# A change to a kernel

A Trainium2 kernel in raw Bass. Each change is traced through the code before it is run; then its result is given, and at the end why.

## The inputs

From the reference program:

~~~python
D_MODEL = 2048
BATCH = 1
SEQ = 256
DEPTH = 2
N_A_LAYERS = DEPTH // 2
N_B_LAYERS = DEPTH - N_A_LAYERS
SSM_EXPAND = 2
D_INNER = SSM_EXPAND * D_MODEL
SSM_HEADDIM = 64
N_SSM_HEADS = D_INNER // SSM_HEADDIM
N_SSM_GROUPS = 8
HEADS_PER_GROUP = N_SSM_HEADS // N_SSM_GROUPS
D_STATE = 128
CONV_W = 4
SSD_CHUNK = 128
GN = N_SSM_GROUPS * D_STATE
CONV_DIM = D_INNER + 2 * GN
D_IN_PROJ = D_INNER + CONV_DIM + N_SSM_HEADS
HEAD_DIM = 64
N_Q_HEADS = D_MODEL // HEAD_DIM
N_KV_HEADS = 8
Q_PER_KV = N_Q_HEADS // N_KV_HEADS
WINDOW = 128
KV_WIDTH = N_KV_HEADS * HEAD_DIM
ROPE_THETA = 10000.0
ATTN_SCALE = 1.0 / math.sqrt(HEAD_DIM)
D_FF = 4 * D_MODEL
DEEPNORM_ALPHA = (2.0 * DEPTH) ** 0.25
DEEPNORM_BETA = (8.0 * DEPTH) ** -0.25
LN_EPS = 1e-5
RMS_EPS = 1e-5
kernel_name = 'yoco_ssd_swa_sink_hybrid'
_drawn_inputs = setup_inputs
def setup_inputs(seed: int = 0) -> dict:
    key = jax.random.key(seed)
    ks = jax.random.split(key, 20)
    f32 = jnp.float32
    nrm = lambda k, shape, scale: jax.random.normal(k, shape, f32) * scale
    x = jax.random.normal(ks[0], (BATCH, SEQ, D_MODEL), f32)
    a_w_in = nrm(ks[1], (N_A_LAYERS, D_MODEL, D_IN_PROJ), D_MODEL ** -0.5)
    a_conv_w = nrm(ks[2], (N_A_LAYERS, CONV_W, CONV_DIM), CONV_W ** -0.5)
    a_conv_b = nrm(ks[3], (N_A_LAYERS, CONV_DIM), 0.02)
    dt0 = jnp.exp(jax.random.uniform(ks[4], (N_A_LAYERS, N_SSM_HEADS), f32,
                                     math.log(1e-3), math.log(1e-1)))
    a_dt_bias = dt0 + jnp.log(-jnp.expm1(-dt0))
    a_A_log = jnp.log(jax.random.uniform(ks[5], (N_A_LAYERS, N_SSM_HEADS), f32, 1.0, 16.0))
    a_D = 1.0 + nrm(ks[6], (N_A_LAYERS, N_SSM_HEADS), 0.1)
    a_norm_w = 1.0 + nrm(ks[7], (N_A_LAYERS, D_INNER), 0.02)
    a_w_out = nrm(ks[8], (N_A_LAYERS, D_INNER, D_MODEL), DEEPNORM_BETA * D_INNER ** -0.5)
    kv_w = jnp.concatenate([
        nrm(ks[9], (D_MODEL, KV_WIDTH), D_MODEL ** -0.5),
        nrm(ks[10], (D_MODEL, KV_WIDTH), DEEPNORM_BETA * D_MODEL ** -0.5)], axis=1)
    b_w_q = nrm(ks[11], (N_B_LAYERS, D_MODEL, N_Q_HEADS * HEAD_DIM), D_MODEL ** -0.5)
    b_sinks = nrm(ks[12], (N_B_LAYERS, N_Q_HEADS), 0.5)
    b_w_o = nrm(ks[13], (N_B_LAYERS, N_Q_HEADS * HEAD_DIM, D_MODEL),
                DEEPNORM_BETA * (N_Q_HEADS * HEAD_DIM) ** -0.5)
    mlp_w1 = nrm(ks[14], (DEPTH, D_MODEL, D_FF), DEEPNORM_BETA * D_MODEL ** -0.5)
    mlp_w2 = nrm(ks[15], (DEPTH, D_FF, D_MODEL), DEEPNORM_BETA * D_FF ** -0.5)
    ln_g = 1.0 + nrm(ks[16], (DEPTH, 2, D_MODEL), 0.02)
    ln_b = nrm(ks[17], (DEPTH, 2, D_MODEL), 0.02)
    return {'x': x, 'a_w_in': a_w_in, 'a_conv_w': a_conv_w, 'a_conv_b': a_conv_b,
            'a_dt_bias': a_dt_bias, 'a_A_log': a_A_log, 'a_D': a_D, 'a_norm_w': a_norm_w,
            'a_w_out': a_w_out, 'kv_w': kv_w, 'b_w_q': b_w_q, 'b_sinks': b_sinks,
            'b_w_o': b_w_o, 'mlp_w1': mlp_w1, 'mlp_w2': mlp_w2, 'ln_g': ln_g, 'ln_b': ln_b}
def setup_inputs(seed=0):
    import zlib
    import numpy as np
    out = dict(_drawn_inputs(seed))
    spreads = {}
    factors = {'a_conv_b': 6.149, 'a_norm_w': 23.728, 'b_sinks': 29.712}
    for name, (base, spread) in spreads.items():
        noise = np.random.default_rng([zlib.crc32(name.encode()), seed]).standard_normal(out[name].shape)
        drawn = base * np.exp(spread * noise) if base else spread * noise
        out[name] = __import__('jax').numpy.asarray(drawn.astype(out[name].dtype))
    for name, factor in factors.items():
        out[name] = (out[name] * factor).astype(out[name].dtype)
    return out
~~~

## The kernel

This version passes the check below. Parts that the changes do not touch are left out, as marked.

~~~python
from collections import defaultdict
from contextlib import contextmanager
import numpy as np
import concourse.bass as bass
from concourse import mybir
F32 = mybir.dt.float32
F32R = mybir.dt.float32r
ACT = mybir.ActivationFunctionType
ALU = mybir.AluOpType
AX = mybir.AxisListType
P = 128
T = 256
NH = T // P
D = 2048
KT = D // P
DI = 4096
NG = 8
GH = 8
HD = 64
GW = GH * HD
DS = 128
NHD = NG * GH
# ... lines 23 to 26 left out
BLK = 512
# ... lines 28 to 30 left out
NEG = -1.0e30
COL_Z, COL_XS, COL_B, COL_C, COL_DT = 0, DI, 2 * DI, 2 * DI + NG * DS, 2 * DI + 2 * NG * DS
CH = 1024
RAW = 4
RING = 8
# ... lines 36 to 42 stand in the diff
        self.eng, self.by_dma = eng, by_dma
        self.n = defaultdict(int)
        self.base = defaultdict(int)
    def step(self, sem):
        return 16 if sem in self.by_dma else 1
    def up(self, sem):
        self.n[sem] += 1
        return self.step(sem)
    def now(self, sem, back=0):
        return (self.base[sem] + (self.n[sem] - back)) * self.step(sem)
    def next(self, sem, k=1):
        self.n[sem] += k
        return self.now(sem)
# ... lines 56 to 58 left out
    def loop(self, times, before, times_of):
        start = dict(self.n)
        per = {sem: times_of * (n - before.get(sem, 0)) for sem, n in start.items()}
        with self.eng.Fori(0, times) as i:
            for sem, k in per.items():
                if k:
                    self.base[sem] = i * k
            yield i
        for sem, n in self.n.items():
            assert n - start.get(sem, 0) == per.get(sem, 0), (sem, n - start.get(sem, 0), per.get(sem, 0))
        for sem, k in per.items():
            self.base[sem] = 0
            self.n[sem] = start[sem] + k * times
def build(nc, t, out):
# ... lines 73 to 78 left out
    cross_out = nc.alloc_semaphore("cross_out")
    dve_step = nc.alloc_semaphore("dve_step")
    pool_step = nc.alloc_semaphore("pool_step")
    selection_ready = nc.alloc_semaphore("selection_ready")
    heads_selected = nc.alloc_semaphore("heads_selected")
    nab_ready = nc.alloc_semaphore("nab_ready")
    uexp_ready = nc.alloc_semaphore("uexp_ready")
# ... lines 86 to 91 stand in the diff
    z_tanh_done = nc.alloc_semaphore("z_tanh_done")
    xdt_ready = nc.alloc_semaphore("xdt_ready")
    m_ready = nc.alloc_semaphore("m_ready")
    y_ready = nc.alloc_semaphore("y_ready")
    y_squared = nc.alloc_semaphore("y_squared")
# ... lines 97 to 111 left out
    full = [nc.alloc_semaphore(f"full{b}") for b in range(8)]
    free = [nc.alloc_semaphore(f"free{b}") for b in range(8)]
# ... lines 114 to 125 left out
    at = [(nc.sbuf_base + 31) // 32 * 32]
    def place(name, shape, dt=F32, offset=None):
        size = int(np.prod(shape[1:])) * 4
        if offset is None:
            offset = at[0]
            at[0] += (size + 31) // 32 * 32
        return nc.alloc_sbuf_tensor_at(name, shape, dt, offset=offset)
    raw = place("raw", [P, RAW, CH])
    whi = place("whi", [P, RING, CH], F32R)
    wlo = place("wlo", [P, RING, CH], F32R)
    actA = place("actA", [P, KT, 2, T], F32R)
    y_at = at[0]
    actB = place("actB", [P, KT, 2, T], F32R)
    yT = place("yT", [P, DI // P, T], F32, y_at)
    res_at = at[0]
# ... lines 141 to 153 stand in the diff
    lng = place("lng", [P, 4, KT])
    lnb = place("lnb", [P, 4, KT])
    dt = place("dt", [P, NH, NHD])
    te = place("te", [P, NHD])
    ecs = place("ecs", [P, NHD])
    Dsk = place("Dsk", [P, NHD])
    cosb = place("cosb", [P, NH, 32])
    sinb = place("sinb", [P, NH, 32])
    sink = place("sink", [P, 32])
    small = place("small", [P, 112])
    scr = (at[0] + 31) // 32 * 32
    space = nc.sbuf_usable_end - scr
    def region(start, limit):
        pos = [start]
        def put(name, shape, dtype=F32):
            x = place(name, shape, dtype, pos[0])
            pos[0] += (int(np.prod(shape[1:])) * 4 + 31) // 32 * 32
            assert pos[0] <= limit, (name, pos[0] - limit)
            return x
        return put
    end = nc.sbuf_usable_end
    put = region(res_at, res_at + NH * D * 4)
    em = put("em", [P, NH, GH * P])
    xdt = put("xdt", [P, NH, GW])
    xD = put("xD", [P, NH, GW])
    xin = place("xin", [P, NH, D], F32, res_at)
# ... lines 180 to 186 stand in the diff
    zs = put("zs", [P, NH, GW])
    xde = put("xde", [P, GW])
    bcb = put("bcb", [P, 3, P])
    st = put("st", [P, GW])
    put = region(y_at, y_at + KT * 2 * T * 4)
    kst = put("kst", [P, K_END])
# ... lines 193 to 195 left out
    dtb = put("dtb", [P, NHD])
    alg = put("alg", [P, NHD])
    eA = put("eA", [P, NHD])
# ... lines 199 to 205 stand in the diff
    gb = place("gb", [P, 2, D], F32, scr)
    put = region(scr + 2 * D * 4, end)
    mcross = put("mcross", [P, 2, T])
    fb = put("fb", [P, 2, T])
    fsq = put("fsq", [P, 2, T])
    hf = put("hf", [P, 2, BLK])
    put = region(scr + 2 * D * 4, end)
    ropeA = put("ropeA", [P, BLK])
    ropeB = put("ropeB", [P, BLK])
# ... lines 215 to 225 stand in the diff
    mvb = small[:, 10:14].rearrange("p (c k) -> p c k", c=2)
    bst = small[:, 16:64].rearrange("p (c k) -> p c k", c=2)
    mx, mm_, nm, sb_, es, rs, den, rinv = [small[:, 64 + 4 * i:68 + 4 * i] for i in range(8)]
    def column_chunk(w, r, c, n=BLK):
        rows = CH // n * P
        return w[bass.ds(r, rows), bass.ds(c, n)].rearrange("(k p) n -> p k n", p=P)
    def group_chunks(g, first=False):
        cols = [COL_B + g * DS, COL_C + g * DS] + [COL_XS + g * GW + i * P for i in range(4)]
        if first:
            cols.insert(2, COL_DT - NHD)
# ... lines 236 to 250 left out
    with block:
        @block.sync
        def _(e):
# ... lines 254 to 284 left out
            before = dict(C.n)
# ... lines 286 to 292 left out
            def mlp(layer):
                before = dict(C.n)
# ... lines 295 to 314 left out
        def _(e):
# ... lines 316 to 326 left out
            def row_tile(b, act, ready={}, inside={}):
# ... lines 328 to 330 left out
                for h in range(2):
                    s = chunk()
                    for k in range(8):
# ... lines 334 to 341 left out
                        last = e.matmul(ps[:, b, T:2 * T], wlo[:, s, w], act[:, kt, 0, :],
                                        start=False, stop=(kt == KT - 1))
                    last.then_inc(w_used, C.up(w_used))
            def column_chunk_products(b0, act, c, ready=0):
# ... lines 346 to 348 left out
                for k in range(2):
                    kt = 2 * c + k
                    w = slice(k * BLK, (k + 1) * BLK)
                    for h in range(NH):
# ... lines 353 to 355 left out
                        last = e.matmul(ps[:, b0 + h, :], act[:, kt, 1, tk], whi[:, s, w], start=False,
# ... lines 357 to 368 left out
            def column_block_by_halves(b0, act, ready=((), ()), after=((), ())):
                slots = []
                for h in range(NH):
                    fill(b0 + h)
                    tk = slice(h * P, (h + 1) * P)
                    for c in range(8):
# ... lines 375 to 378 left out
                        for k in range(2):
# ... lines 380 to 384 left out
                            last = e.matmul(ps[:, b0 + h, :], act[:, kt, 1, tk], hi_w, start=False, stop=(kt == KT - 1))
# ... lines 386 to 396 left out
            def transposes(b, tiles, counted=True):
                fill(b, counted)
                for i, x in enumerate(tiles):
                    last = e.transpose(ps[:, b, i * P:(i + 1) * P], x, ident[:, :])
                last.then_inc(full[b], C.up(full[b]))
# ... lines 402 to 406 left out
            def vector_transposes():
                e.wait_ge(vectors_in, C.next(vectors_in, 6))
                fill(6)
                for k in range(5):
                    last = e.transpose(ps[:, 6, k * 48:(k + 1) * 48], vst[0:48, k, :], ident[0:48, 0:48])
                last = e.transpose(ps[:, 6, 240:272], nst[0:32, :], ident[0:32, 0:32])
                last.then_inc(full[6], C.up(full[6]))
                fill(7)
                for k in range(2):
                    last = e.transpose(ps[:, 7, k * 64:(k + 1) * 64], gst[0:64, k, :], ident[0:64, 0:64])
                last.then_inc(full[7], C.up(full[7]))
# ... lines 418 to 423 left out
            def dt_sums():
# ... lines 425 to 427 left out
                for c in range(NH):
                    last = e.matmul(ps[:, 4, c * NHD:(c + 1) * NHD], kst[:, K_TRI:K_TRI + P],
                                    dv[:, 11, c * NHD:(c + 1) * NHD], start=True, stop=True)
                last.then_inc(full[4], C.up(full[4]))
                fill(5)
                e.matmul(ps[:, 5, 0:NHD], kst[:, K_STRI:K_STRI + P], dv[:, 11, 0:NHD],
# ... lines 434 to 440 stand in the diff
                    transposes(4 + c, [xT[:, par, 2 + i, c * P:(c + 1) * P] for i in range(4)])
                fill(6)
                e.transpose(ps[:, 6, 0:P], xT[:, par, 0, 0:P], ident[:, :])
                for c in range(NH):
                    tk = slice(c * P, (c + 1) * P)
                    last = e.matmul(ps[:, 6, (1 + c) * P:(2 + c) * P], xT[:, par, 0, tk], xT[:, par, 1, tk],
                                    start=True, stop=True)
# ... lines 448 to 465 stand in the diff
                e.wait_ge(m_ready, C.next(m_ready))
                fill(b)
                for h in range(GH):
                    last = e.matmul(ps[:, b, h * HD:(h + 1) * HD], em[:, c, h * P:(h + 1) * P],
                                    xdt[:, c, h * HD:(h + 1) * HD], start=True, stop=True)
                last.then_inc(full[b], C.up(full[b]))
            def s4():
                e.wait_ge(xdt_ready, C.next(xdt_ready))
                fill(4)
                e.matmul(ps[:, 4, :], bcb[:, 0, :], xde[:, :], start=True, stop=True).then_inc(full[4], C.up(full[4]))
                intra(0, 5)
            def s5(par):
# ... lines 478 to 480 left out
                e.matmul(ps[:, 6, :], xT[:, par, 1, P:T], st[:, :], start=True, stop=True).then_inc(
# ... lines 482 to 510 left out
            before = dict(C.n)
# ... lines 512 to 529 left out
            def mlp(by_halves):
# ... lines 531 to 533 left out
                before = dict(C.n)
# ... lines 535 to 551 left out
            def scores(b, c, j):
                kv = 2 * b + j
                if c == 0:
# ... lines 555 to 557 left out
                    for i in range(4):
                        last = e.matmul(ps[:, 4, i * P:(i + 1) * P], qT[:, i, 0:P], kz[:, kv, 0:P],
# ... lines 560 to 562 left out
                for half in range(2):
# ... lines 564 to 567 left out
                    for i in range(2):
                        last = e.matmul(ps[:, 4 + half, i * T:(i + 1) * T], qT[:, 2 * half + i, P:T], kz[:, kv, :],
# ... lines 570 to 579 left out
            def values(b, c, j):
# ... lines 581 to 584 left out
                for i in range(4):
                    for kc in range(1 + c):
                        last = e.matmul(ps[:, 6, i * HD:(i + 1) * HD], pT[:, (1 + c) * i + kc, :],
# ... lines 588 to 619 left out
            for b in range(QB):
                b0 = 2 * ((b + 1) % 2)
# ... lines 622 to 638 left out
        def _(e):
            C = Counts(e, by_dma)
            C.n[w_used] = -1
            def split_weights():
                i = C.n[w_hi_done]
                if i < TOTAL:
                    s, r = i % RING, i % RAW
                    e.wait_ge(loaded[r], C.next(loaded[r]))
                    e.activation(whi[:, s, :], raw[:, r, :], ACT.Copy).then_inc(w_hi_done, C.up(w_hi_done))
# ... lines 648 to 652 left out
            def products():
                e.wait_ge(w_used, C.now(w_used))
            def hi(dst, src):
                e.activation(dst, src, ACT.Copy).then_inc(act_hi_done, C.up(act_hi_done))
# ... lines 657 to 664 left out
            x_hi(1)
            split_weights()
            x_hi(2)
            x_hi(3)
            for _ in range(LEAD - 1):
                split_weights()
            C.n[full[6]] += 1
            C.n[full[7]] += 1
# ... lines 673 to 681 stand in the diff
            def dt_cross():
                products()
                e.activation(dth[:, 0, :], ps[:, 4, T:2 * T], ACT.Copy).then_inc(cross_out, C.up(cross_out))
            def dt_exp():
                C.n[full[5]] += 1
                e.wait_ge(nab_ready, C.next(nab_ready))
                e.activation(dv[:, 2, :], dv[:, 1, :], ACT.Exp).then_inc(uexp_ready, C.up(uexp_ready))
            def dt_decays():
                e.wait_ge(cs_ready, C.next(cs_ready))
                e.activation(ecs[:, :], dv[:, 9, NHD:2 * NHD], ACT.Exp)
                e.wait_ge(full[5], C.next(full[5]))
# ... lines 693 to 704 stand in the diff
            def z_tanh():
                products()
                for c in range(NH):
# ... lines 708 to 716 stand in the diff
                    e.activation(em[:, c, hh * BLK:(hh + 1) * BLK], ps[:, b, :], ACT.Exp).then_inc(free[b], C.up(free[b]))
            def a4():
                e.wait_ge(full[4], C.next(full[4], 2))
                e.activation(st[:, :], ps[:, 4, :], ACT.Copy).then_inc(free[4], C.up(free[4]))
                C.n[full[4]] += 1
            def square(c):
                e.wait_ge(y_ready, C.next(y_ready))
                e.activation(em[:, c, 0:GW], yb[:, c, :], ACT.Square, accum_out=ss[:, c:c + 1]).then_inc(
                    y_squared, C.up(y_squared))
                if c:
                    C.n[full[6]] += 1
                    C.n[full[7]] += 1
            def scale_y():
                e.wait_ge(rstd_ready, C.next(rstd_ready))
                for c in range(NH):
                    e.activation(xdt[:, c, :], yb[:, c, :], ACT.Copy, scale=rstd[:, c:c + 1]).then_inc(
                        y_normed, C.up(y_normed))
            def first_group():
# ... lines 735 to 737 left out
                cross(0)
# ... lines 739 to 811 left out
            before = dict(C.n)
# ... lines 813 to 843 left out
            def affine(l, h, g, buf):
# ... lines 845 to 847 left out
                for i in range(4):
                    kt = 4 * g + i
                    last = e.activation(buf[:, 1, i * P:(i + 1) * P], ps[:, bank, i * P:(i + 1) * P], ACT.Identity,
                                        bias=lnb[:, l, kt:kt + 1], scale=lng[:, l, kt:kt + 1])
                last.then_inc(act_affine, C.up(act_affine))
# ... lines 853 to 860 left out
            def norm(l, buf, taken=6):
# ... lines 862 to 865 left out
                for h in range(NH):
# ... lines 867 to 874 left out
                    affine_of_dve(h, 3, buf)
# ... lines 876 to 881 left out
                hi(actB[:, i, 0, :], fsq[:, i % 2, :])
            def mlp_slab(taken=0):
# ... lines 884 to 896 stand in the diff
                before = dict(C.n)
                mlp_slab()
                with C.loop(2, before, 1):
                    mlp_slab()
                mlp_slab(taken)
            for b, k in FULLS[0].items():
# ... lines 903 to 907 left out
            def kz_out():
                for h in range(NH):
                    e.wait_ge(full[6 + h], C.next(full[6 + h]))
                    for j in range(2):
                        rows = slice(j * HD, (j + 1) * HD)
                        last = e.activation(kz[rows, :, h * P:(h + 1) * P].rearrange("p (t j) n -> p t j n", j=2)[:, :, j, :],
                                            tiles(6 + h)[rows, :, :], ACT.Copy)
                    last.then_inc(free[6 + h], C.up(free[6 + h]))
            def qT_out():
                for h in range(NH):
                    e.wait_ge(full[6 + h], C.next(full[6 + h]))
                    e.activation(qT[:, :, h * P:(h + 1) * P], tiles(6 + h), ACT.Copy).then_inc(
                        free[6 + h], C.up(free[6 + h]))
            def exps(c):
# ... lines 922 to 932 left out
                e.activation(es[:, :], sb_[:, :], ACT.Exp).then_inc(exps_ready, C.up(exps_ready))
# ... lines 934 to 975 left out
        def _(e):
            C = Counts(e, by_dma)
            C.n[w_used] = -1
            def split_weights():
                i = C.n[w_split]
                if i < TOTAL:
                    s, r = i % RING, i % RAW
                    e.wait_ge(w_hi_done, C.next(w_hi_done))
                    e.tensor_tensor(wlo[:, s, :], raw[:, r, :], whi[:, s, :].bitcast(F32), ALU.subtract).then_inc(
# ... lines 985 to 988 left out
            def products():
                e.wait_ge(w_used, C.now(w_used))
            def lo(dst, src, hi_part, done=act_split):
                e.wait_ge(act_hi_done, C.next(act_hi_done))
                e.tensor_tensor(dst, src, hi_part.bitcast(F32), ALU.subtract).then_inc(done, C.up(done))
            def tiles(b):
                return ps[:, b, :].rearrange("p (t n) -> p t n", n=P)
            def heads(x, n=GH):
                return x.rearrange("p (h d) -> p h d", h=n)
            def per_head(x, g):
                return x[:, bass.ds(g * GH, GH)].unsqueeze(2).broadcast_to([P, GH, HD])
            def x_lo(g):
                for h in range(NH):
                    b = 2 + (2 * g + h) % 6
                    e.wait_ge(full[b], C.next(full[b]))
# ... lines 1004 to 1009 stand in the diff
            x_lo(2)
            x_lo(3)
            for _ in range(LEAD - 1):
                split_weights()
            def vectors_out():
                e.wait_ge(full[6], C.next(full[6]))
                cwv = cw[:, :].rearrange("p (g s k) -> p g s k", g=NG, s=6)
# ... lines 1017 to 1032 left out
            def dt_add():
                e.wait_ge(cross_out, C.next(cross_out))
                e.tensor_tensor(dth[:, 1, :], ps[:, 4, 0:T], dth[:, 0, :], ALU.add).then_inc(free[4], C.up(free[4]))
                e.wait_ge(free[4], C.now(free[4]))
                e.memset(small[:, 95:96], 0.0).then_inc(dt_summed, C.up(dt_summed))
            v, nab, u, den_, rec, s_, s2_, q_, lp, cs, dA = [dv[:, i, :] for i in (0, 1, 2, 3, 4, 5, 6, 7, 8, 9, 11)]
            def softplus():
                e.wait_ge(per_head_in, C.next(per_head_in, 3))
                e.wait_ge(full[5], C.next(full[5]))
                e.tensor_tensor(v.rearrange("p (c h) -> p c h", c=NH),
                                ps[:, 5, 0:2 * P].rearrange("p (c n) -> p c n", c=NH)[:, :, NHD:2 * NHD],
                                dtb[:, :].unsqueeze(1).broadcast_to([P, NH, NHD]), ALU.add).then_inc(
                                    free[5], C.up(free[5]))
                e.wait_ge(free[5], C.now(free[5]))
                e.scalar_tensor_tensor(nab, v, -1.0, v, ALU.mult, ALU.min).then_inc(nab_ready, C.up(nab_ready))
                e.wait_ge(uexp_ready, C.next(uexp_ready))
                e.tensor_scalar(den_, u, 2.0, None, ALU.add).then_inc(dve_step, C.up(dve_step))
# ... lines 1050 to 1052 left out
                e.tensor_tensor(s_, u, rec, ALU.mult).then_inc(dve_step, C.up(dve_step))
                e.wait_ge(dve_step, C.now(dve_step))
                e.tensor_tensor(s2_, s_, s_, ALU.mult).then_inc(dve_step, C.up(dve_step))
                e.wait_ge(dve_step, C.now(dve_step))
                e.tensor_scalar(q_, s2_, 1.0 / 15, None, ALU.mult).then_inc(dve_step, C.up(dve_step))
                e.wait_ge(dve_step, C.now(dve_step))
                for k in (13, 11, 9, 7, 5, 3):
                    e.scalar_tensor_tensor(q_, q_, 1.0 / k, s2_, ALU.add, ALU.mult).then_inc(dve_step, C.up(dve_step))
                    e.wait_ge(dve_step, C.now(dve_step))
                e.scalar_tensor_tensor(lp, q_, 1.0, s_, ALU.add, ALU.mult).then_inc(dve_step, C.up(dve_step))
                e.wait_ge(dve_step, C.now(dve_step))
                e.tensor_scalar(lp, lp, 2.0, None, ALU.mult).then_inc(dve_step, C.up(dve_step))
                e.wait_ge(dve_step, C.now(dve_step))
                dtf = dt[:, :, :].rearrange("p c h -> p (c h)")
                e.scalar_tensor_tensor(dtf, v, 0.0, lp, ALU.max, ALU.add).then_inc(dve_step, C.up(dve_step))
                e.wait_ge(dve_step, C.now(dve_step))
                e.scalar_tensor_tensor(
                    dv[:, 11, :].rearrange("p (c h) -> p c h", c=NH), dt[:, :, :], -1.0,
                    eA[:, :].unsqueeze(1).broadcast_to([P, NH, NHD]), ALU.mult, ALU.mult).then_inc(dt_ready, C.up(dt_ready))
            def dt_sums():
                e.wait_ge(full[4], C.next(full[4]))
                e.tensor_copy(cs, ps[:, 4, 0:2 * NHD]).then_inc(free[4], C.up(free[4]))
# ... lines 1075 to 1083 stand in the diff
                C.n[full[6]] += 1
            def conv(i, par):
# ... lines 1086 to 1092 stand in the diff
                    dve_step, C.up(dve_step))
                e.wait_ge(dve_step, C.now(dve_step))
                for k in (2, 1):
                    e.scalar_tensor_tensor(xh[:, x, :], xpad[:, x, k:k + T], w[k], xh[:, x, :], ALU.mult, ALU.add).then_inc(
                        dve_step, C.up(dve_step))
                    e.wait_ge(dve_step, C.now(dve_step))
                e.scalar_tensor_tensor(xh[:, x, :], xpad[:, x, 0:T], w[0], xh[:, x, :], ALU.mult, ALU.add).then_inc(
                    conv_done, C.up(conv_done))
            def silu(i, par):
                e.wait_ge(tanh_done, C.next(tanh_done))
                e.scalar_tensor_tensor(xT[:, par, i, :], thb[:, i % 2, :], 1.0, xh[:, i % 2, :],
                                                  ALU.add, ALU.mult).then_inc(xT_ready, C.up(xT_ready))
            def z_out():
                for c in range(NH):
                    e.wait_ge(z_tanh_done, C.next(z_tanh_done))
                    e.scalar_tensor_tensor(zs[:, c, :], yb[:, c, :], 1.0, ps[:, 2 + c, :],
                                                                ALU.add, ALU.mult).then_inc(
                                                                    free[2 + c], C.up(free[2 + c]))
            def d1(c, g):
                e.wait_ge(full[4 + c], C.next(full[4 + c]))
                e.tensor_tensor(heads(xdt[:, c, :]), heads(ps[:, 4 + c, :]), per_head(dt[:, c, :], g),
                                                 ALU.mult).then_inc(dve_step, C.up(dve_step))
                e.tensor_tensor(heads(xD[:, c, :]), heads(ps[:, 4 + c, :]), per_head(Dsk, g),
                                                     ALU.mult).then_inc(free[4 + c], C.up(free[4 + c]))
                if c:
# ... lines 1118 to 1131 stand in the diff
            def d4():
                e.wait_ge(full[5], C.next(full[5]))
                e.tensor_tensor(yb[:, 0, :], ps[:, 5, :], xD[:, 0, :], ALU.add).then_inc(free[5], C.up(free[5]))
# ... lines 1135 to 1138 left out
            def d5(g):
                e.wait_ge(full[6], C.next(full[6]))
                e.tensor_tensor(heads(xde[:, :]), heads(ps[:, 6, :]), per_head(ecs, g), ALU.mult).then_inc(
                    free[6], C.up(free[6]))
                e.wait_ge(free[6], C.now(free[6]))
                e.tensor_tensor(xde[:, :], xde[:, :], xD[:, 1, :], ALU.add).then_inc(dve_step, C.up(dve_step))
                e.wait_ge(dve_step, C.now(dve_step))
                e.wait_ge(full[7], C.next(full[7]))
                e.tensor_tensor(yb[:, 1, :], ps[:, 7, :], xde[:, :], ALU.add).then_inc(free[7], C.up(free[7]))
                e.wait_ge(free[7], C.now(free[7]))
                gate(1)
            def d8(c, g):
                e.wait_ge(full[4 + c], C.next(full[4 + c]))
                e.tensor_tensor(
                    yT[:, bass.ds(4 * g, 4), c * P:(c + 1) * P], tiles(4 + c),
                    nw[:, bass.ds(4 * g, 4)].unsqueeze(2).broadcast_to([P, 4, P]), ALU.mult).then_inc(
# ... lines 1155 to 1192 left out
            def group(g, par):
                step()
                e.tensor_copy(cwg[:, par, :], cw[:, bass.ds(g * 30, 30)]).then_inc(dve_step, C.up(dve_step))
# ... lines 1196 to 1199 left out
                step()
                conv(0, par)
# ... lines 1202 to 1207 stand in the diff
                conv(1, par)
                step()
# ... lines 1210 to 1234 left out
            before = dict(C.n)
# ... lines 1236 to 1251 left out
            def add(nb, h, first=False):
# ... lines 1253 to 1259 left out
            def block_stats(nb, h):
                b = 2 * (nb % 2) + h
                e.wait_ge(free[b], C.now(free[b]))
                e.bn_stats(bst[:, h, nb * 6:(nb + 1) * 6], res[:, h, nb * BLK:(nb + 1) * BLK]).then_inc(
# ... lines 1264 to 1268 left out
            g7 = NG - 1
            step()
# ... lines 1271 to 1276 stand in the diff
            d23(0)
            step()
# ... lines 1279 to 1307 left out
            def affine(l, h, g, buf):
                e.wait_ge(full[4 + g], C.next(full[4 + g]))
                e.wait_ge(act_split, C.now(act_split))
                for i in range(4):
                    kt = 4 * g + i
                    last = e.tensor_scalar(buf[:, 0, i * P:(i + 1) * P], ps[:, 4 + g, i * P:(i + 1) * P],
# ... lines 1314 to 1412 left out
            def mlp():
                before = dict(C.n)
# ... lines 1415 to 1544 left out
            assert all(C.n[full[b]] == k for b, k in FULLS[2].items()), {b: C.n[full[b]] for b in FULLS[2]}
            norm(2, hf)
            mlp()
            last_norm()
# ... lines 1549 to 1557 stand in the diff
                e.tensor_tensor(var, var, epsilon, ALU.add).then_inc(pool_step, C.up(pool_step))
                e.wait_ge(pool_step, C.now(pool_step))
                e.tensor_tensor(rstd, var, mhalf, ALU.pow).then_inc(rstd_ready, C.up(rstd_ready))
            def norm_rstd():
                for h in range(NH):
                    e.wait_ge(mean_var_ready, C.next(mean_var_ready))
                    e.tensor_tensor(var[:, h:h + 1], mvb[:, h, 1:2], epsilon[:, h:h + 1], ALU.add).then_inc(
                        pool_step, C.up(pool_step))
                    e.wait_ge(pool_step, C.now(pool_step))
                    e.tensor_tensor(rstd[:, h:h + 1], var[:, h:h + 1], mhalf[:, h:h + 1], ALU.pow).then_inc(
                        rstd_ready, C.up(rstd_ready))
            for dst, src in ((vst[0:48, 0:4, :], t["conv_w"][0].rearrange("k (t p) -> t k p", p=P)),
# ... lines 1570 to 1573 left out
                             (sink[:, :], t["sinks"].broadcast_to([P, 32]))):
                e.dma_start(dst, src).then_inc(vectors_in, C.up(vectors_in))
            for dst, src in ((dtb, t["dt_bias"]), (alg, t["A_log"]), (Dsk, t["Dskip"])):
                e.dma_start(dst[:, :], src.broadcast_to([P, NHD])).then_inc(per_head_in, C.up(per_head_in))
# ... lines 1578 to 1597 stand in the diff
            def gains(l):
                for i, src in enumerate((t["ln_g"], t["ln_b"])):
                    e.dma_start(gb[:, i, :], src[l // 2, l % 2:l % 2 + 1, :].broadcast_to([P, D])).then_inc(
                        gains_in, C.up(gains_in))
            norm_rstd()
            e.wait_ge(w_used, C.next(w_used, 2 + NG * GROUP_CHUNKS + 2 * SLAB_CHUNKS))
# ... lines 1604 to 1608 left out
            e.wait_ge(res_ready, C.next(res_ready))
            gains(2)
            norm_rstd()
# ... lines 1612 to 1618 stand in the diff
    c = np.zeros((P, K_END), np.float32)
# ... lines 1620 to 1629 stand in the diff
        c[:, K_COS + 32 * h:K_COS + 32 * h + 32] = np.cos(ang[h * P:(h + 1) * P])
        c[:, K_SIN + 32 * h:K_SIN + 32 * h + 32] = np.sin(ang[h * P:(h + 1) * P])
# ... lines 1632 to 1654 left out
~~~

## The check

Each version is built for the chip and then run in the instruction-level simulator with its race detector on. The run must end, and the outputs must be finite and agree with the reference within bounds. A version can fail by a data race, a semaphore race, a deadlock, NaN or inf, wrong values, a read of memory that it has not written, or a refusal by the build. The simulator fills memory that was never written with NaN and refuses most reads of bytes that still belong to an earlier tile.

## Change 1, to the kernel above

~~~diff
--- before.py
+++ after.py
@@ -36,7 +36,7 @@
 LEAD = 6
 GROUP_CHUNKS = 20
 SLAB_CHUNKS = 32
-K_ID, K_TRI, K_STRI, K_SMASK, K_AMASK, K_SEL, K_COS, K_SIN, K_END = 0, 128, 256, 384, 512, 768, 832, 896, 960
+K_ID, K_TRI, K_STRI, K_AMASK, K_SEL, K_COS, K_SIN, K_END = 0, 128, 256, 384, 640, 672, 736, 800
 OUTPUT_PIECES = [(h, slice(c, c + BLK)) for h in range(NH) for c in range(0, D, BLK)]
 class Counts:
     def __init__(self, eng, by_dma):
@@ -86,6 +86,7 @@
     dt_ready = nc.alloc_semaphore("dt_ready")
     cs_ready = nc.alloc_semaphore("cs_ready")
     cs_split = nc.alloc_semaphore("cs_split")
+    cs_turned = nc.alloc_semaphore("cs_turned")
     conv_done = nc.alloc_semaphore("conv_done")
     tanh_done = nc.alloc_semaphore("tanh_done")
     xT_ready = nc.alloc_semaphore("xT_ready")
@@ -141,13 +142,13 @@
     res = place("res", [P, NH, D])
     ident = place("ident", [P, P])
     ident_r = place("ident_r", [P, P], F32R)
-    smask_r = place("smask_r", [P, P], F32R)
+    tri = place("tri", [P, P])
     amask_r = place("amask_r", [P, 2, P], F32R)
-    cs2 = place("cs2", [P, NH, P], F32R)
-    ncs2 = place("ncs2", [P, NH, P], F32R)
-    sel2 = place("sel2", [P, NHD])
+    csx = place("csx", [P, NH, 2, P], F32R)
+    css = place("css", [P, NH, 2, P], F32R)
+    selg = place("selg", [P, 4 * GH])
     sel_at = at[0]
-    sel8 = place("sel8", [P, GH, P], F32R)
+    csm = place("csm", [P, GH, P], F32R)
     cw = place("cw", [P, NG * 6 * 5])
     cwg = place("cwg", [P, 2, 30])
     nw = place("nw", [P, DI // P])
@@ -180,7 +181,6 @@
     put = region(scr, end)
     xT = put("xT", [P, 2, 6, T])
     xpad = put("xpad", [P, 2, 3 + T + 1])
-    crossb = put("crossb", [P, 2, T])
     xh = put("xh", [P, 2, T])
     thb = put("thb", [P, 2, T])
     yb = put("yb", [P, NH, GW])
@@ -199,7 +199,7 @@
     dv = put("dv", [P, 12, NH * NHD])
     dth = place("dth", [P, 2, T], F32, y_at + 16 * 1024)
     csr = place("csr", [P, NH, NHD], F32R, y_at + 24 * 1024)
-    cshl = place("cshl", [P, NH, 2, NHD], F32, y_at + 25 * 1024)
+    csrc = place("csrc", [P, 2, NH, NG, 4, GH], F32, y_at + 25 * 1024)
     assert y_at + 16 * 1024 > y_at + 4 * (K_END + 5 * P + P + 2 * P + 3 * NHD + 12 * P)
     act1 = place("act1", [P, KT, 2, T], F32R, scr)
     hf_early = place("hf_early", [P, 2, BLK], F32, y_at)
@@ -215,11 +215,11 @@
     qtok = put("qtok", [P, NH, BLK])
     kz = put("kz", [P, KV, T])
     vtok = place("vtok", [P, NH, BLK], F32, sel_at)
-    otok = put("otok", [P, BLK])
     put = region(scr, scr + 2 * D * 4)
     pb = put("pb", [P, 4, T])
     pT = put("pT", [P, 8, P])
     qT = put("qT", [P, 4, T])
+    otok = put("otok", [P, BLK])
     ps = nc.alloc_psum_tensor("ps", [P, 8, BLK], F32)
     ss, var, rstd = small[:, 0:2], small[:, 2:4], small[:, 4:6]
     mhalf, per_gw, epsilon = [small[:, k:k + 2] for k in (8, 96, 98)]
@@ -434,7 +434,9 @@
                                        start=True, stop=True).then_inc(full[5], C.up(full[5]))
             def cs_transposes():
                 e.wait_ge(cs_split, C.next(cs_split))
-                transposes(6, [cshl[:, c, :, :].rearrange("p a n -> p (a n)") for c in range(NH)])
+                for k in range(2):
+                    transposes(6 + k, [csrc[:, k, c, 4 * i:4 * i + 4, :, :].rearrange("p g a n -> p (g a n)")
+                                       for c in range(NH) for i in range(2)])
             def s1(par):
                 e.wait_ge(xT_ready, C.now(xT_ready))
                 for c in range(NH):
@@ -448,18 +450,14 @@
                 last.then_inc(full[6], C.up(full[6]))
             def seg(c, hh, b):
                 fill(b)
-                o = ps[:, b, :].rearrange("p (h n) -> p h n", h=4)
-                e.matmul(o, ident_r[:, :], smask_r[:, :].unsqueeze(1).broadcast_to([P, 4, P]), start=True, stop=False)
-                e.matmul(o, ncs2[:, c, :], sel8[:, 4 * hh:4 * hh + 4, :], start=False, stop=False)
-                for h in range(4):
-                    last = e.matmul(ps[:, b, h * P:(h + 1) * P], sel8[:, 4 * hh + h, :], cs2[:, c, :],
-                                    start=False, stop=(h == 3))
-                last.then_inc(full[b], C.up(full[b]))
+                e.matmul(ps[:, b, :].rearrange("p (h n) -> p h n", h=4), css[:, c, 0, :], csm[:, 4 * hh:4 * hh + 4, :],
+                         start=True, stop=True).then_inc(full[b], C.up(full[b]))
             def s2():
                 e.wait_ge(heads_selected, C.next(heads_selected))
                 seg(0, 0, 7)
                 seg(0, 1, 6)
             def s3():
+                e.wait_ge(heads_selected, C.next(heads_selected))
                 seg(1, 0, 7)
                 seg(1, 1, 6)
             def intra(c, b):
@@ -673,9 +671,9 @@
             def constants_out():
                 e.wait_ge(consts_in, C.next(consts_in))
                 e.activation(ident_r[:, :], ident[:, :], ACT.Copy)
-                e.activation(smask_r[:, :], kst[:, K_SMASK:K_SMASK + P], ACT.Copy)
+                e.activation(tri[:, :], kst[:, K_TRI:K_TRI + P], ACT.Copy)
                 e.activation(amask_r[:, :, :].rearrange("p a n -> p (a n)"), kst[:, K_AMASK:K_AMASK + 2 * P], ACT.Copy)
-                e.activation(sel2[:, :], kst[:, K_SEL:K_SEL + NHD], ACT.Copy).then_inc(
+                e.activation(selg[:, :], kst[:, K_SEL:K_SEL + 4 * GH], ACT.Copy).then_inc(
                     selection_ready, C.up(selection_ready))
                 e.wait_ge(per_head_in, C.next(per_head_in, 3))
                 e.activation(eA[:, :], alg[:, :], ACT.Exp)
@@ -693,12 +691,22 @@
                 e.activation(te[:, :], ps[:, 5, 0:NHD], ACT.Exp).then_inc(free[5], C.up(free[5]))
             def dt_cs2():
                 e.wait_ge(full[6], C.next(full[6]))
-                e.activation(cs2[:, :, :].rearrange("p c n -> p (c n)"), ps[:, 6, 0:T], ACT.Copy)
-                e.activation(ncs2[:, :, :].rearrange("p c n -> p (c n)"), ps[:, 6, 0:T], ACT.Copy,
-                                           scale=-1.0).then_inc(free[6], C.up(free[6]))
-            def cross(i, b0=0, buf=crossb):
+                e.activation(csx[:, :, :, :].rearrange("p c t n -> p (c t n)"), ps[:, 6, :], ACT.Copy).then_inc(
+                    free[6], C.up(free[6]))
+                e.wait_ge(full[7], C.next(full[7]))
+                e.activation(css[:, :, :, :].rearrange("p c t n -> p (c t n)"), ps[:, 7, :], ACT.Copy).then_inc(
+                    free[7], C.up(free[7]))
+                e.wait_ge(free[6], C.now(free[6]))
+                e.wait_ge(free[7], C.now(free[7]))
+                e.activation(var, ident[:, 0:2], ACT.Copy, scale=0.0).then_inc(cs_turned, C.up(cs_turned))
+            def cross(i):
                 products()
-                e.activation(buf[:, i % 2, :], ps[:, b0 + i % 2, T:2 * T], ACT.Copy).then_inc(cross_out, C.up(cross_out))
+                e.activation(xpad[:, i % 2, 3:3 + T], ps[:, i % 2, T:2 * T], ACT.Copy).then_inc(
+                    cross_out, C.up(cross_out))
+            def mlp_cross(i):
+                products()
+                e.activation(mcross[:, i % 2, :], ps[:, 4 + i % 2, T:2 * T], ACT.Copy).then_inc(
+                    cross_out, C.up(cross_out))
             def tanh(i):
                 e.wait_ge(conv_done, C.next(conv_done))
                 e.activation(thb[:, i % 2, :], xh[:, i % 2, :], ACT.Tanh).then_inc(tanh_done, C.up(tanh_done))
@@ -708,9 +716,7 @@
                     e.activation(yb[:, c, :], ps[:, 2 + c, :], ACT.Tanh, scale=0.5).then_inc(
                         z_tanh_done, C.up(z_tanh_done))
             def a1():
-                e.wait_ge(full[6], C.next(full[6]))
-                e.activation(bcb[:, :, :].rearrange("p a n -> p (a n)"), ps[:, 6, 0:3 * P], ACT.Copy).then_inc(
-                    free[6], C.up(free[6]))
+                C.n[full[6]] += 1
             def decay(c):
                 for hh, b in ((0, 7), (1, 6)):
                     e.wait_ge(full[b], C.next(full[b]))
@@ -884,13 +890,13 @@
                 for i in range(SLAB_CHUNKS):
                     step()
                     if i and i % 2 == 0:
-                        cross(i // 2 - 1, 4, mcross)
+                        mlp_cross(i // 2 - 1)
                     if i > 1 and i % 2:
                         f_hi(i // 2 - 1)
                 for i in range(SLAB_CHUNKS - taken):
                     step()
                     if i == 0:
-                        cross(15, 4, mcross)
+                        mlp_cross(15)
                     if i == 1:
                         f_hi(15)
             def mlp(taken=0):
@@ -1004,6 +1010,7 @@
                     tk = slice(h * P, (h + 1) * P)
                     lo(actA[:, 4 * g:4 * g + 4, 1, tk], tiles(b), actA[:, 4 * g:4 * g + 4, 0, tk])
             e.memset(xpad[:, :, 0:3], 0.0)
+            e.memset(csrc[:, :, :, :, :, :].rearrange("p k c g a n -> p (k c g a n)"), 1.0)
             x_lo(0)
             x_lo(1)
             split_weights()
@@ -1075,9 +1082,14 @@
                 e.wait_ge(free[4], C.now(free[4]))
                 e.tensor_copy(csr[:, :, :], cs.rearrange("p (c h) -> p c h", c=NH)).then_inc(cs_ready, C.up(cs_ready))
                 e.wait_ge(cs_ready, C.now(cs_ready))
-                e.tensor_copy(cshl[:, :, 0, :], csr[:, :, :].bitcast(F32))
-                e.tensor_tensor(cshl[:, :, 1, :], cs.rearrange("p (c h) -> p c h", c=NH),
-                                             csr[:, :, :].bitcast(F32), ALU.subtract).then_inc(cs_split, C.up(cs_split))
+                hi_cs = csr[:, :, :].bitcast(F32).rearrange("p c (g n) -> p c g n", n=GH)
+                all_cs = cs.rearrange("p (c g n) -> p c g n", c=NH, n=GH)
+                e.tensor_copy(csrc[:, 0, :, :, 0, :], hi_cs)
+                e.tensor_tensor(csrc[:, 0, :, :, 1, :], all_cs, hi_cs, ALU.subtract)
+                e.tensor_scalar(csrc[:, 1, :, :, 2, :], hi_cs, -1.0, None, ALU.mult)
+                e.tensor_tensor(csrc[:, 1, :, :, 3, :], hi_cs, all_cs, ALU.subtract).then_inc(cs_split, C.up(cs_split))
+                C.n[free[7]] += 1
+                C.n[full[7]] += 1
                 C.n[free[5]] += 1
                 C.n[full[5]] += 1
                 C.n[free[6]] += 1
@@ -1086,7 +1098,7 @@
                 x = i % 2
                 w = [cwg[:, par, i * 5 + k:i * 5 + k + 1] for k in range(5)]
                 e.wait_ge(cross_out, C.next(cross_out))
-                e.tensor_tensor(xpad[:, x, 3:3 + T], ps[:, x, 0:T], crossb[:, x, :], ALU.add).then_inc(
+                e.tensor_tensor(xpad[:, x, 3:3 + T], ps[:, x, 0:T], xpad[:, x, 3:3 + T], ALU.add).then_inc(
                     free[x], C.up(free[x]))
                 e.wait_ge(free[x], C.now(free[x]))
                 e.tensor_scalar(xh[:, x, :], xpad[:, x, 3:3 + T], w[3], w[4], ALU.mult, ALU.add).then_inc(
@@ -1118,14 +1130,20 @@
                     e.wait_ge(dve_step, C.now(dve_step))
                     e.tensor_tensor(heads(xde[:, :]), heads(xdt[:, 0, :]), per_head(te, g), ALU.mult).then_inc(
                         xdt_ready, C.up(xdt_ready))
+            def bc_out():
+                e.wait_ge(full[6], C.next(full[6]))
+                e.tensor_copy(bcb[:, 0, :], ps[:, 6, 0:P])
+                e.tensor_tensor(bcb[:, 1:3, :], ps[:, 6, P:3 * P].rearrange("p (c n) -> p c n", c=NH),
+                                tri[:, :].unsqueeze(1).broadcast_to([P, NH, P]), ALU.mult).then_inc(
+                                    free[6], C.up(free[6]))
             def d23(c):
                 e.wait_ge(free[7], C.next(free[7]))
-                e.wait_ge(free[6], C.next(free[6], 1 if c else 2))
+                e.wait_ge(free[6], C.next(free[6]))
                 C.n[full[7]] += 1
-                C.n[full[6]] += 1 if c else 2
+                C.n[full[6]] += 1
                 x = em[:, c, :].rearrange("p (h n) -> p h n", h=GH)
-                e.tensor_tensor(x, x, bcb[:, 1 + c, :].unsqueeze(1).broadcast_to([P, GH, P]), ALU.mult).then_inc(
-                    m_ready, C.up(m_ready))
+                e.scalar_tensor_tensor(x, x, 1.0, bcb[:, 1 + c, :].unsqueeze(1).broadcast_to([P, GH, P]),
+                                       ALU.min, ALU.mult).then_inc(m_ready, C.up(m_ready))
             def gate(c):
                 e.scalar_tensor_tensor(yb[:, c, :], yb[:, c, :], 0.5, zs[:, c, :], ALU.mult, ALU.mult).then_inc(
                     y_ready, C.up(y_ready))
@@ -1202,6 +1220,7 @@
                 step()
                 d1(0, g - 1)
                 step()
+                bc_out()
                 silu(0, par)
                 d1(1, g - 1)
                 step()
@@ -1271,6 +1290,7 @@
             silu(5, 1)
             split_y(0)
             z_out()
+            bc_out()
             d1(0, g7)
             d1(1, g7)
             step()
@@ -1549,9 +1569,13 @@
         @block.gpsimd
         def _(e):
             C = Counts(e, by_dma)
-            def select(g):
-                e.tensor_copy(sel8[:, :, :], sel2[:, bass.ds(g * GH, GH)].unsqueeze(2)
-                                          .broadcast_to([P, GH, P])).then_inc(heads_selected, C.up(heads_selected))
+            def select(g, c):
+                i = g // 4
+                e.tensor_tensor(csm[:, :, :], csx[:, c, i, :].bitcast(F32).unsqueeze(1).broadcast_to([P, GH, P]),
+                                selg[:, (g % 4) * GH:(g % 4 + 1) * GH].unsqueeze(2).broadcast_to([P, GH, P]),
+                                ALU.mult).then_inc(heads_selected, C.up(heads_selected))
+            def seg_read(g, c):
+                e.wait_ge(full[6], 3 + 4 * g + 2 + c)
             def group_rstd():
                 e.tensor_tensor(var, ss, per_gw, ALU.mult).then_inc(pool_step, C.up(pool_step))
                 e.wait_ge(pool_step, C.now(pool_step))
@@ -1578,20 +1602,18 @@
             for x, value in ((mhalf, -0.5), (per_gw, 1.0 / GW), (epsilon, EPS)):
                 e.memset(x, value)
             e.wait_ge(selection_ready, C.next(selection_ready))
-            e.memset(var, 0.0).then_inc(pool_step, C.up(pool_step))
-            select(0)
-            def turn(g):
-                e.wait_ge(m_ready, C.next(m_ready, 2))
-                select(g)
+            e.wait_ge(cs_turned, C.next(cs_turned))
+            select(0, 0)
+            for g in range(NG):
+                seg_read(g, 0)
+                select(g, 1)
+                if g + 1 < NG:
+                    seg_read(g, 1)
+                    if g == 3:
+                        e.tensor_copy(css[:, :, 0, :], css[:, :, 1, :])
+                    select(g + 1, 0)
                 e.wait_ge(y_squared, C.next(y_squared, 2))
                 group_rstd()
-            before = dict(C.n)
-            turn(1)
-            with C.loop(NG - 2, before, 1) as i:
-                turn(i + 2)
-            e.wait_ge(m_ready, C.next(m_ready, 2))
-            e.wait_ge(y_squared, C.next(y_squared, 2))
-            group_rstd()
             e.wait_ge(yT_done, C.next(yT_done))
             for h in range(NH):
                 e.dma_start(res[:, h, :], t["x"][0, h * P:(h + 1) * P, :]).then_inc(x_again_in, C.up(x_again_in))
@@ -1612,7 +1634,7 @@
             e.wait_ge(res_ready, C.next(res_ready))
             gains(3)
             norm_rstd()
-FULLS = {0: {4: 26, 5: 27, 6: 35, 7: 26}, 2: {4: 46, 5: 39, 6: 76, 7: 51}}
+FULLS = {0: {4: 26, 5: 27, 6: 35, 7: 27}, 2: {4: 46, 5: 39, 6: 76, 7: 52}}
 TOTAL = 2 + NG * GROUP_CHUNKS + 2 * SLAB_CHUNKS + 8 * 2 * SLAB_CHUNKS + 16 + 32 + 32
 def constants():
     i = np.arange(P)
@@ -1620,10 +1642,10 @@
     c[:, K_ID:K_ID + P] = np.eye(P)
     c[:, K_TRI:K_TRI + P] = i[:, None] <= i[None, :]
     c[:, K_STRI:K_STRI + P] = i[:, None] > i[None, :]
-    c[:, K_SMASK:K_SMASK + P] = np.where(i[:, None] <= i[None, :], 0.0, NEG)
     c[:, K_AMASK:K_AMASK + P] = np.where(i[None, :] > i[:, None], 0.0, NEG)
     c[:, K_AMASK + P:K_AMASK + 2 * P] = np.where(i[None, :] <= i[:, None], 0.0, NEG)
-    c[:, K_SEL:K_SEL + NHD] = i[:, None] % NHD == np.arange(NHD)[None, :]
+    at = np.arange(4 * GH)
+    c[:, K_SEL:K_SEL + 4 * GH] = (i[:, None] // 32 == at[None, :] // GH) & (i[:, None] % GH == at[None, :] % GH)
     freq = np.float32(10000.0) ** (-np.arange(0, HD, 2, dtype=np.float32) / np.float32(HD))
     ang = np.arange(T, dtype=np.float32)[:, None] * freq[None, :]
     for h in range(NH):
~~~

### Trace

1. Hunks in order.
- Constants: K_SMASK goes, K_SEL shrinks to 32 columns, K_END 800.
- Semaphore `cs_turned` is new.
- Buffers: `tri` for `smask_r`; `csx`, `css` `[P,2,2,P]` for `cs2`, `ncs2`; `selg` for `sel2`; `csm` for `sel8`; `crossb` gone; `csrc` for `cshl`; `otok` moves to scr+12 KiB.
- PE: `cs_transposes` fills banks 6 and 7; `seg` is one matmul; `s3` waits `heads_selected`.
- ACT: `tri`, `selg`, `dt_cs2`, `cross` into `xpad`, `mlp_cross`, `a1` only counts.
- DVE: memset of `csrc`, four writes, `conv` in place, `bc_out`, `d23` with a min.
- Pool: `select(g, c)`, `seg_read`, unrolled groups.
- FULLS bank 7 gains 1.

2. Does the algebra hold? `csrc` row blocks: k=0 holds hi, lo, 1, 1; k=1 holds 1, 1, -hi, -lo, since `hi_cs - all_cs` is -lo. A slice `4*i:4*i+4` gives 4·4·8 = 128 columns, so partition p = 32(g%4)+8a+n after transposition. Bank columns run (c,i), matching `[P, NH, 2, P]`. `selg` is 1 where p//32 = g%4 and p%8 = h. For g=5, h=2: rows 34, 42, 50, 58. Then `csm` keeps hi[j], lo[j], 1, 1, and `css` supplies 1, 1, -hi[s], -lo[s]: the sum is cs[j]-cs[s], partition s, column j. This is the old orientation.

3. For g≥4, `css[:, c, 0, :]` must hold the second half. `e.tensor_copy(css[:, :, 0, :], css[:, :, 1, :])` runs at g=3 after `seg_read(3, 1)`, before `select(4, 0)` signals. Both Pool instructions cover the same partitions, so each core takes them in its own order, and the PE waits on the later increment.

4. Pool thresholds. Full[6] before groups: x bank sequence 2,3,4,5,6,7,2,3 gives 1, vectors 2, cs 3. Each group adds s1, seg(0,1), seg(1,1), s5: 4, and 3+32 = 35 equals FULLS. `seg_read(0,0)` waits 5 = seg(0,1,6); `seg_read(0,1)` waits 6; g=3 gives 17 and 18; g=7, c=0 gives 33, seg(0,1) of the last group. Matmuls complete in program order, as the Trainium skill states on its TensorE page, so bank 7's seg has also read `csm`. `heads_selected` rises 16 times, against two PE waits in each of 8 groups. Bank 7: 1+1+1+24 = 27.

5. Can Pool hang? `select(g+1, 1)` follows `group_rstd` of g. PE's s3 of g+1 would hang if issued ahead of y of g. `yb` and `xdt` are shared: `scale_y` writes `xdt` that `d1` of the next group overwrites, and DVE runs `d1` g-1 inside slot g. The stages therefore look sequential; PE's exact group order is left out.

6. `cs_turned`: ACT waits `C.now(free[6])`. ACT's printed lines count full but not DVE's frees, so its value is probably 1, while vectors already freed the bank once. Is that wait vacuous? Possibly. The `var` activation is nonetheless queued after the `csx` and `css` copies, and ACT's queue is strict FIFO per the Trainium skill's TensorE page; the increment comes from the later engine instruction. PE reads `css` only behind fill(7), which needs the css copy's own free[7]. So the vacuous wait costs nothing visible. `var` is rewritten by Pool only after that signal.

7. The removed Pool memset on `pool_step` took its count with it. `per_gw` is first read after `y_squared`, downstream of `heads_selected`, which follows the memsets.

8. Bank 6 counts. DVE before groups: vectors 1, cs 2. `bc_out` takes free 3 and d23(0) waits 4; formerly `next(…, 2)` also gave 4. ACT's `a1` skips one full. `bcb` is read by d23 after free[6] reached 4, which includes bc_out's own increment. PE's `s4` reads `bcb[:, 0]` behind `xdt_ready`, raised by `d1(1)`, issued after bc_out in both the loop and the tail. `tri` is written in constants_out before `eA`, long ahead through uexp_ready.

9. `xpad` now takes ACT's cross part. Cross(i) reuses the buffer of i-2, whose taps are read until `conv_done`. Products alone, through free[x], cover only the first add. The closing order is `tanh(i-2)`, which waits `conv_done`, ahead of cross(i) on ACT. The ACT call order is left out; printed DVE order is conv(0), silu(0), conv(1), and silu waits tanh, so tanh(0) ahead of cross(2) is the natural placement. Not proven.

10. Space: fixed buffers grow 4096-2048-128 = 1920 bytes. Fixed sum 163840+10880+4224 = 178944. With about 212992 usable, 34048 remain less `sbuf_base`. First scr region 32288, `act1` 32768, attention region 16384+16384 = 32768. These fit by about 1280 bytes if the base is small. `pb`, `pT`, `qT`, `otok` use 14 KiB of 16. `csrc` spans y_at+25K to 29K, clear of `csr` and `dth`; yT reaches it only in groups 6 and 7.

11. `otok` now overlaps `gb[:, 1]`. `gains(2)` follows a `res_ready` wait and left-out lines; pb, pT and qT already needed such protection, but whether it also covers the later otok read cannot be seen.

12. Mask moved from before the exponential to after. For j<s the argument is positive. With dt0 near 0.1 and A near 16, the sum over 128 tokens passes 88, so `em` can become inf. `d23` applies `ALU.min` with 1.0 before multiplying, so inf becomes 1, and `tri` has zeroed `bcb` there: 1·0 = 0. For j≥s the value is at most 1 up to rounding. No NaN arises and no consumer reads `em` ahead of `m_ready`. A simulator that refuses a transient inf would stop here; the stated rule asks only for finite outputs.

13. Operands: bc_out reads PSUM once per instruction with `tri` in SBUF; Pool touches SBUF only; `seg` streams 512 columns into one bank. The csrc patterns merge to two free dims.

14. Weighing: no certain fault appears. The riskiest new access is `em` holding inf, closed by `ALU.min, ALU.mult` in d23; next are the xpad reuse, the otok overlap and the SBUF margin. The forecast is a pass, with the transient inf as the main doubt.

Verdict before the run: it passes the check (chance of passing: 68 in 100).

### Result

The version produced NaN or inf.

~~~text
NonfiniteError: dt.float32@ps_set+3072:[[4096, 128], [1, 512]]_acted has 1 nonfinite elements, 0.00152587890625%
~~~

## Trying a fix

Step 12 found this: the transient inf is refused. Offset 3072 is 6·512, bank 6; 1 of 128·512 elements is 0.0015 percent, so `ACT.Exp` in `decay` overflows there. `ALU.min` comes too late; ACT must clamp each argument at zero before Exp, in both banks.

~~~diff
--- before.py
+++ after.py
@@ -88,4 +88,5 @@
     cs_split = nc.alloc_semaphore("cs_split")
     cs_turned = nc.alloc_semaphore("cs_turned")
+    decay_clamped = nc.alloc_semaphore("decay_clamped")
     conv_done = nc.alloc_semaphore("conv_done")
     tanh_done = nc.alloc_semaphore("tanh_done")
@@ -721,5 +722,8 @@
                 for hh, b in ((0, 7), (1, 6)):
                     e.wait_ge(full[b], C.next(full[b]))
-                    e.activation(em[:, c, hh * BLK:(hh + 1) * BLK], ps[:, b, :], ACT.Exp).then_inc(free[b], C.up(free[b]))
+                    half = em[:, c, hh * BLK:(hh + 1) * BLK]
+                    e.activation(half, ps[:, b, :], ACT.Relu, scale=-1.0).then_inc(decay_clamped, C.up(decay_clamped))
+                    e.wait_ge(decay_clamped, C.now(decay_clamped))
+                    e.activation(half, half, ACT.Exp, scale=-1.0).then_inc(free[b], C.up(free[b]))
             def a4():
                 e.wait_ge(full[4], C.next(full[4], 2))
~~~

Relu of the negated argument, negated again, is min(x, 0), so Exp stays at or below about 1 and unmasked decays keep their values. The new semaphore orders Relu before Exp on ACT; `free[b]` still rises once, after `em` is complete. No buffer grows. The new count must repeat per group in ACT's loop, as `free[7]` does. The xpad reuse and otok overlap remain possible hidden faults, but a pass is likelier. Chance of passing: 78 in 100.

The patched version passed the check.

The pass confirms that `decay` overflowed and that clamping before Exp cures it; the patched version was not run on a chip. "ACT must clamp" is too strong: a clamp by VectorE before Exp would also keep the argument at or below zero. The message shows the overflow in bank 6 alone; bank 7 holds the same form of argument for the other four heads. The lines that call `decay` are left out, so that the new count repeats rightly there is shown by the pass, not by the printed code. Each bank is now held through Exp although only Relu reads it, and `ALU.min` is left nearly redundant. The xpad and otok hunks are part of the patched version, so the pass covers them under this check.

## Why change 1 failed

The deciding rule is the check's: a version fails by NaN or inf, and the message applies that to an activation's own result. Before the change, `smask_r` added NEG where column j precedes partition s, so Exp gave 0 there. After it the argument there is the bare cs[j]-cs[s], which is positive, and for one element of the bank its Exp left the fp32 range.

On a chip the failing version likely computes the same: the code caps any large or infinite value at 1 and `tri` zeroes its factor. No chip run exists.

The trace in hindsight. Step 12 found the event and dismissed it: "the stated rule asks only for finite outputs". The check also lists "NaN or inf" as a failure of its own, without limiting it to the outputs. The step's own sum passing 88 should then have decided the forecast. Step 14 calls the access "closed by `ALU.min, ALU.mult`", which holds for the final value only.

Step 6 suspected that the waits in `dt_cs2` are vacuous. No printed ACT line counts the vectors' release of banks 6 and 7, so in `dt_cs2` ACT's count for `free[6]` and `free[7]` is likely 1, a value that release could already meet; the two waits then prove nothing about the copies. The order that remains is that a later ScalarE instruction than the copies raises `cs_turned`. The version before the change, which passes, rests on the same order in `constants_out`, where only the last of four copies raises `selection_ready`. The patched version keeps the two waits and passed, and no error was reported for them.

To carry over. When a mask moves from before an Exp to after it, bound the unmasked argument against fp32 overflow and test the Exp's own output against the finiteness check; a later min protects only what follows it.
